# A change to a kernel

A Trainium2 kernel in Tile for eight cores. Each change is traced through the code before it is run; then its result is given, and at the end why.

## The inputs

From the reference program:

~~~python
D_MODEL = 2048
BATCH = 1
SEQ = 512
DEPTH = 1
PLE_DIM = 256
A_HEADS = 16
A_KV_GROUPS = 4
A_REP = A_HEADS // A_KV_GROUPS
HEAD_DIM = 64
A_WIDTH = A_HEADS * HEAD_DIM
A_KV_WIDTH = A_KV_GROUPS * HEAD_DIM
CMP_LEN = 32
CMP_STRIDE = 16
CMP_RATIO = CMP_LEN // CMP_STRIDE
SEL_BLOCK = 64
SEL_TOP_N = 16
WINDOW = 512
Q_BLOCK = 128
FORCE_BONUS = 1000.0
B_WIDTH = D_MODEL // 2
B_GROUPS = 8
B_GROUP_DIM = B_WIDTH // B_GROUPS
B_CHUNK = 128
N_BRANCHES = 2
NEG = -1e30
EPS = 1e-6
IN_SPLITS = [A_WIDTH,
             6 * A_KV_WIDTH,
             3 * A_HEADS,
             A_WIDTH,
             2 * B_WIDTH,
             B_WIDTH,
             N_BRANCHES * D_MODEL]
IN_WIDTH = int(sum(IN_SPLITS))
SPLIT_IDX = [int(c) for c in np.cumsum(IN_SPLITS)[:-1]]
kernel_name = "hybrid_nsa_gmlp_gated_block"
_drawn_inputs = setup_float32
def setup_float32(seed: int = 0) -> dict:
    key = jax.random.key(0)
    ks = jax.random.split(key, 24)
    f32 = jnp.float32
    nrm = lambda k, shape, sc: jax.random.normal(k, shape, f32) * sc
    L = DEPTH
    return {
        "x": nrm(ks[0], (BATCH, SEQ, D_MODEL), 1.0),
        "p": nrm(ks[1], (DEPTH, BATCH, SEQ, PLE_DIM), 1.0),
        "norm_g": 1.0 + nrm(ks[2], (L, D_MODEL), 0.05),
        "w_in": nrm(ks[3], (L, D_MODEL, IN_WIDTH), D_MODEL ** -0.5),
        "cmp_pe_k": nrm(ks[4], (L, CMP_LEN, HEAD_DIM), 0.1),
        "cmp_w1_k": nrm(ks[5], (L, CMP_LEN, HEAD_DIM, HEAD_DIM), (CMP_LEN * HEAD_DIM) ** -0.5),
        "cmp_w2_k": nrm(ks[6], (L, HEAD_DIM, HEAD_DIM), HEAD_DIM ** -0.5),
        "cmp_pe_v": nrm(ks[7], (L, CMP_LEN, HEAD_DIM), 0.1),
        "cmp_w1_v": nrm(ks[8], (L, CMP_LEN, HEAD_DIM, HEAD_DIM), (CMP_LEN * HEAD_DIM) ** -0.5),
        "cmp_w2_v": nrm(ks[9], (L, HEAD_DIM, HEAD_DIM), HEAD_DIM ** -0.5),
        "ln_v_g": 1.0 + nrm(ks[10], (L, B_WIDTH), 0.05),
        "ln_v_b": nrm(ks[11], (L, B_WIDTH), 0.02),
        "sgu_w": nrm(ks[12], (L, B_GROUPS, B_CHUNK, B_CHUNK), B_CHUNK ** -0.5),
        "sgu_b": 1.0 + nrm(ks[13], (L, B_GROUPS, B_CHUNK), 0.05),
        "w_up_a": nrm(ks[14], (L, A_WIDTH, D_MODEL), A_WIDTH ** -0.5),
        "w_up_b": nrm(ks[15], (L, B_WIDTH, D_MODEL), B_WIDTH ** -0.5),
        "w_out": nrm(ks[16], (L, D_MODEL, D_MODEL), D_MODEL ** -0.5),
        "w_ple": nrm(ks[17], (L, PLE_DIM, D_MODEL), PLE_DIM ** -0.5),
        "w_ple_gate": nrm(ks[18], (L, D_MODEL, D_MODEL), D_MODEL ** -0.5),
        "final_g": 1.0 + nrm(ks[19], (D_MODEL,), 0.05),
    }
def setup_float32(seed=0):
    import zlib
    import numpy as np
    out = dict(_drawn_inputs(seed))
    spreads = {}
    factors = {'norm_g': 2.693,
     'cmp_pe_k': 8.0,
     'cmp_w1_k': 4.451,
     'cmp_w2_k': 4.421,
     'cmp_pe_v': 21.044,
     'ln_v_g': 8.0,
     'ln_v_b': 33.621,
     'sgu_b': 6.026}
    for name, (base, spread) in spreads.items():
        noise = np.random.default_rng([zlib.crc32(name.encode()), seed]).standard_normal(out[name].shape)
        drawn = base * np.exp(spread * noise) if base else spread * noise
        out[name] = __import__('jax').numpy.asarray(drawn.astype(out[name].dtype))
    for name, factor in factors.items():
        out[name] = (out[name] * factor).astype(out[name].dtype)
    return out
def setup_inputs():
    return {k: jnp.asarray(v).astype(jnp.bfloat16) for k, v in setup_float32(0).items()}
~~~

## The kernel

This version passes the check below. Lines that stand in the diff are not repeated here, as marked.

~~~python
import numpy as np
from concourse import mybir
import concourse.bass as bass
ALL = ("core_a", "core_b", "hbm")
BF = mybir.dt.bfloat16
F32 = mybir.dt.float32
A = mybir.AluOpType
AF = mybir.ActivationFunctionType
AX = mybir.AxisListType.X
NEG = -1e30
EPS = 1e-6
OQ, OKV, OG, OZA, OUV, OZB, OM = 0, 1024, 2560, 2608, 3632, 5680, 6704
def input_shard_spec():
    return {
        "sgu_w": (None, ALL, None, None),
        "sgu_b": (None, ALL, None),
        "ln_v_g": (None, ALL),
        "ln_v_b": (None, ALL),
        "w_up_a": (None, None, ALL),
        "w_up_b": (None, None, ALL),
        "w_out": (None, None, ALL),
        "w_ple": (None, None, ALL),
        "w_ple_gate": (None, None, ALL),
        "final_g": (ALL,),
    }
def kernel(tc, ins, outs):
    nc = tc.nc
# ... lines 28 to 33 stand in the diff
    with (
        tc.sbuf_pool(name="big", bufs=1) as P,
        tc.sbuf_pool(name="work", bufs=3) as W,
        tc.psum_pool(name="pacc", bufs=3) as PA,
# ... lines 38 to 43 stand in the diff
        kap = pid % 2
        kvoff = OKV + 256 * kap + 64 * (pid // 2)
# ... lines 46 to 94 stand in the diff
        nc.sync.dma_start(out=lnb[:], in_=ins["ln_v_b"][0:1, :].to_broadcast([128, 128]))
        sgw = P.tile([128, 128], BF, name="sgw")
# ... lines 97 to 104 stand in the diff
            nc.gpsimd.memset(t[:], 0.0)
            nc.gpsimd.affine_select(out=t[:], in_=t[:], pattern=[[-1, 128]], compare_op=A.not_equal, fill=1.0, base=0, channel_multiplier=1)
        onesf = P.tile([128, 128], F32, name="onesf")
        nc.gpsimd.memset(onesf[:], 1.0)
        ones1 = P.tile([1, 128], BF, name="ones1")
        nc.gpsimd.memset(ones1[:], 1.0)
        nhalf = P.tile([128, 4], F32, name="nhalf")
        nc.gpsimd.memset(nhalf[:], -0.5)
        D = W.tile([128, 512], F32, name="D", tag="f2", bufs=4)
        nc.gpsimd.iota(D[:], pattern=[[-1, 512]], base=384, channel_multiplier=1, allow_small_or_imprecise_dtypes=True)
        Dc = P.tile([128, 4, 32], F32, name="Dc")
        nc.gpsimd.iota(Dc[:], pattern=[[128, 4], [-16, 32]], base=-31, channel_multiplier=1, allow_small_or_imprecise_dtypes=True)
        rowv = P.tile([128, 4], F32, name="rowv")
        nc.gpsimd.memset(rowv[:], 1.0)
        nc.gpsimd.affine_select(out=rowv[:], in_=rowv[:], pattern=[[128, 4]], compare_op=A.is_ge, fill=0.0, base=-31, channel_multiplier=1)
        nsl = P.tile([128, 2], F32, name="nsl")
        nc.gpsimd.tensor_scalar(nsl[:], sl[:], -1.0, None, A.mult)
        T = P.tile([128, 2, 512], F32, name="T")
        Tc = P.tile([128, 4, 2, 32], F32, name="Tc")
        for h in range(2):
            nc.gpsimd.tensor_scalar(T[:, h, :], D[:], nsl[:, h:h + 1], None, A.mult)
# ... lines 126 to 137 stand in the diff
                inc = cc.remote_dma_broadcast_einops(dst, src, remote_sem=s, repeat=pat)
                cc.wait_inc(s, inc, acquire=[dst])
        with tc.collective(replica_groups=[list(range(8))], shared_outs=[t[:] for t in shared], sems=len(shared)) as cc:
            cur = (cc, iter(cc.sems))
            pg = PT.tile([128, 1024], BF, name="tp")
            nc.tensor.transpose(pg[:, 0:16], g16[:], ident[0:16, 0:16])
# ... lines 144 to 150 stand in the diff
                for c in range(4 * j, 4 * j + 4):
                    tp = PT.tile([128, 1024], BF, name="tp")
                    for i in range(4):
                        nc.tensor.transpose(tp[:, i * 128:(i + 1) * 128], xt[:, i, c * 128:(c + 1) * 128], ident[:])
                    if c % 2 == 0:
                        nc.vector.tensor_scalar(xT[:, c, :], tp[:, 0:512], gT[:, c:c + 1], None, A.mult)
                    else:
                        nc.scalar.activation(xT[:, c, :], tp[:, 0:512], AF.Copy, scale=gT[:, c:c + 1])
# ... lines 159 to 172 stand in the diff
            for i in range(4):
                nc.vector.tensor_scalar(dg[:, i, :], identf[:], r[:, i:i + 1], None, A.mult)
            pR = PS.tile([128, 512], F32, name="s")
# ... lines 176 to 187 stand in the diff
            peT = P.tile([64, 32], F32, name="peT")
            nc.vector.tensor_copy(peT[:], pp[0:64, 0:32])
            kc = P.tile([64, 2, 32, 16], BF, name="kc")
            for hh in range(2):
                nc.gpsimd.tensor_tensor(
                    kc[:, hh, :, :], cT[0:64, :].rearrange("p (n l) -> p n l", l=16),
                    peT[:, 16 * hh:16 * hh + 16].unsqueeze(1).to_broadcast([64, 32, 16]), A.add)
            ph = PS.tile([128, 512], F32, name="s")
            for l in range(32):
                hh, ll = l // 16, l % 16
                nc.tensor.matmul(ph[0:64, 0:31], lhsT=w1[:, l, :], rhs=kc[:, hh, hh:hh + 31, ll], start=(l == 0), stop=(l == 31))
            hid = P.tile([64, 32], BF, name="hid")
            hth = P.tile([64, 32], F32, name="hth")
            nc.scalar.activation(hth[:, 0:31], ph[0:64, 0:31], AF.Tanh, scale=0.5)
# ... lines 202 to 210 stand in the diff
            gs = P.tile([128, 4, 3, 16], F32, name="gs")
            nc.scalar.activation(gs[:].rearrange("p i b h -> p (i b h)"), gp[:, 0:192], AF.Tanh, scale=0.5)
# ... lines 213 to 218 stand in the diff
                    nc.tensor.matmul(pvn[:, i * 128:(i + 1) * 128], lhsT=xT[:, c, i * 128:(i + 1) * 128], rhs=wv[:, c, :], start=(c == 0), stop=(c == 15))
            gv = P.tile([128, 4, 128], F32, name="gv")
            st = P.tile([128, 4, 6], F32, name="st")
            for i in range(4):
# ... lines 223 to 260 stand in the diff
            pcx = P.tile([128, 8, 32], BF, name="pcx")
            nc.scalar.activation(pcx[:], sc[:], AF.Exp)
            sums = P.tile([128, 4, 3, 2], F32, name="sums")
            nc.vector.reduce_sum(sums[:, :, 0, :], pcx[:].rearrange("p (i h) n -> p i h n", h=2), AX)
            ptc = PT.tile([128, 1024], BF, name="tp")
            for a in range(8):
# ... lines 267 to 281 stand in the diff
                nk = (qb + 1) * 128
                pvp = PV.tile([128, 3, 2, 64], F32, name="pv")
                for h in range(2):
# ... lines 285 to 301 stand in the diff
                    for h in range(2):
                        a = b * 2 + h
                        pr = W.tile([128, 512], BF, name="pr", bufs=4)
                        nc.scalar.activation(pr[:, 0:nk], sbs[a][:, 0:nk], AF.Exp, bias=nm[:, a:a + 1],
                                             accum_out=sums[:, qb, 1 + b, h:h + 1])
                        for kb in range(qb + 1):
                            nc.tensor.transpose(tps[:, (h * (qb + 1) + kb) * 128:(h * (qb + 1) + kb + 1) * 128],
                                                pr[:, kb * 128:(kb + 1) * 128], ident[:])
                    prT = W.tile([128, 1024], BF, name="prT", bufs=2)
                    n2 = 2 * nk
                    if b == 0:
                        nc.scalar.copy(prT[:, 0:n2], tps[:, 0:n2])
                    else:
                        nc.vector.tensor_copy(prT[:, 0:n2], tps[:, 0:n2])
# ... lines 316 to 322 stand in the diff
                nc.vector.tensor_mul(co[:], co[:], gsel[:, qb, :, :])
                tm = W.tile([128, 3, 2, 64], F32, name="tm")
                nc.vector.tensor_tensor(tm[:].rearrange("p b h f -> p (b h) f"), pvp[:].rearrange("p b h f -> p (b h) f"),
                                        co[:].rearrange("p b h -> p (b h)").unsqueeze(2).to_broadcast([128, 6, 64]), A.mult)
                oo = W.tile([128, 128], F32, name="oo")
                ob16 = W.tile([128, 128], BF, name="ob16")
                tmf = tm[:].rearrange("p b h f -> p b (h f)")
                nc.gpsimd.tensor_tensor(oo[:], tmf[:, 0, :], tmf[:, 1, :], A.add)
                nc.gpsimd.tensor_tensor(ob16[:], oo[:], tmf[:, 2, :], A.add)
                po = PT.tile([128, 1024], BF, name="tp")
# ... lines 333 to 384 stand in the diff
                for i in range(4):
                    nc.tensor.transpose(tpp[:, c * 512 + i * 128:c * 512 + (i + 1) * 128], pt[:, i, c * 128:(c + 1) * 128], ident[:])
            nc.scalar.activation(pT[:].rearrange("p c t -> p (c t)"), tpp[:], AF.Copy, scale=0.5)
            mT = [P.tile([128, 2, 256], BF, name=f"mT{h}") for h in range(2)]
            for hf in range(2):
                for n in range(2):
                    acc = PA.tile([128, 2, 256], F32, name="acc")
                    for c in range(8):
                        nc.tensor.matmul(acc[:, 1, :], lhsT=wupb[:, c, n * 128:(n + 1) * 128], rhs=oball[:, c, hf * 256:(hf + 1) * 256], start=(c == 0), stop=(c == 7))
                    for c in range(8):
                        nc.tensor.matmul(acc[:, 0, :], lhsT=wupa[:, c, n * 128:(n + 1) * 128], rhs=oaall[hf][:, c, :], start=(c == 0), stop=(c == 7))
                    m1 = W.tile([128, 256], F32, name="m1", tag="f1", bufs=6)
                    m2 = W.tile([128, 256], F32, name="m2", tag="f1", bufs=6)
                    nc.vector.scalar_tensor_tensor(m1[:], tmb[n][:, hf * 256:(hf + 1) * 256], 1.0, acc[:, 1, :], A.add, A.mult)
# ... lines 399 to 405 stand in the diff
            x2T = [P.tile([128, 2, 256], BF, name=f"x2T{h}") for h in range(2)]
            for hf in range(2):
                ma = mall[hf][:].rearrange("p r (n t) -> p (r n) t", n=2)
                for n in range(2):
                    acc = PA.tile([128, 512], F32, name="acc")
                    for i in range(2):
                        nc.tensor.matmul(acc[:, i * 128:(i + 1) * 128], lhsT=xown[:, hf * 2 + i, n * 128:(n + 1) * 128], rhs=ident[:], start=(i == 0), stop=False)
                    for c in range(16):
# ... lines 414 to 419 stand in the diff
                acc = PA.tile([128, 2, 256], F32, name="acc")
                for c in range(2):
                    nc.tensor.matmul(acc[:, 1, :], lhsT=pT[:, c, i * 128:(i + 1) * 128], rhs=wple[:, c, :], start=(c == 0), stop=(c == 1))
                for c in range(16):
                    nc.tensor.matmul(acc[:, 0, :], lhsT=xa[:, c, ii * 128:(ii + 1) * 128], rhs=wog[:, 16 + c, :], start=(c == 0), stop=(c == 15))
                px = PT.tile([128, 1024], BF, name="tp")
                for n in range(2):
                    nc.tensor.transpose(px[:, n * 128:(n + 1) * 128], x2T[hf][:, n, ii * 128:(ii + 1) * 128], ident[:])
                tg = W.tile([128, 256], F32, name="tg", tag="f1", bufs=6)
                nc.scalar.activation(tg[:], acc[:, 0, :], AF.Tanh, scale=0.5)
                y = W.tile([128, 256], F32, name="y", tag="f1", bufs=6)
                nc.vector.scalar_tensor_tensor(y[:], tg[:], 1.0, acc[:, 1, :], A.add, A.mult)
                x3 = W.tile([128, 256], F32, name="x3", tag="f1", bufs=6)
                nc.vector.tensor_add(x3[:], y[:], px[:, 0:256])
                fs = P.tile([128, 258], BF, name=f"fs{i}")
                sq = W.tile([128, 256], F32, name="sq", tag="f1", bufs=6)
                ss = W.tile([128, 1], F32, name="ss")
                nc.scalar.activation(sq[:], x3[:], AF.Square, accum_out=ss[:])
                nc.vector.tensor_copy(fs[:, 256:257], ss[:])
# ... lines 439 to 450 stand in the diff
~~~

## The check

Each version is built for the chip and then run in the instruction-level simulator with its race detector on. The run must end, and the outputs must be finite and agree with the reference within bounds. A version can fail by a data race, a semaphore race, a deadlock, NaN or inf, wrong values, a read of memory that it has not written, or a refusal by the build. The simulator fills memory that was never written with NaN and refuses most reads of bytes that still belong to an earlier tile. Tile gives a tile its slot at its first write; tiles of one tag take their slots in the order in which the code first writes them, while other ready work may be reordered; a deadlock over slots is found when the kernel is built.

## Change 1, to the kernel above

~~~diff
--- before.py
+++ after.py
@@ -28,6 +28,7 @@
     ds = bass.ds
     pid = nc.sync.partition_id()
     pid_v = nc.vector.partition_id()
+    pid_g = nc.gpsimd.partition_id()
     slopes = np.array([[2.0 ** (-(r + 0.5)), 2.0 ** (-(r + 1.0))] for r in range(8)], dtype=np.float32)
     slope_tab = nc.inline_tensor(slopes, name="slope_tab")
     w_in = ins["w_in"]
@@ -38,6 +39,7 @@
         tc.psum_pool(name="ptr", bufs=2) as PT,
         tc.psum_pool(name="ps", bufs=2) as PS,
         tc.psum_pool(name="pv", bufs=1) as PV,
+        tc.manual_schedule(engines={mybir.EngineType.SP}),
     ):
         xt = P.tile([128, 4, 2048], BF, name="xt", tag="x16")
         wkv = P.tile([128, 16, 240], BF, name="wkv", tag="w8", bufs=2)
@@ -46,49 +48,33 @@
         win3 = lambda off, n: w_in[0, :, ds(off, n)].rearrange("(c p) f -> p c f", p=128)
         g16 = P.tile([16, 128], BF, name="g16")
         nc.scalar.dma_start(out=g16[:], in_=ins["norm_g"][0, :].rearrange("(c p) -> c p", p=128))
+        sl = P.tile([128, 2], F32, name="sl")
+        nc.gpsimd.dma_start(out=sl[:], in_=slope_tab[ds(pid_g, 1), :].to_broadcast([128, 2]))
         xsrc = ins["x"][0].rearrange("(i p) f -> p i f", p=128)
+        kvsrc = w_in[0, :, ds(kvoff, 1536)].rearrange("(c p) (b f) -> p c b f", p=128, f=512)[:, :, :, 0:64]
         for j in range(4):
             nc.sync.dma_start(out=xt[:, :, j * 512:(j + 1) * 512], in_=xsrc[:, :, j * 512:(j + 1) * 512])
+            for b, o in ((0, 0), (2, 64), (1, 128)):
+                nc.sync.dma_start(out=wkv[:, 4 * j:4 * j + 4, o:o + 64], in_=kvsrc[:, 4 * j:4 * j + 4, b, :])
             if j == 0:
-                for b in range(3):
-                    nc.sync.dma_start(out=wkv[:, :, 64 * b:64 * b + 64], in_=win3(kvoff + 512 * b, 64))
                 nc.sync.dma_start(out=wkv[:, :, 192:240], in_=win3(OG, 48))
         def wload(name, off, n):
-            t = P.tile([128, 16, n], BF, name=name, tag="w4" if n == 128 else "w8", bufs=3 if n == 128 else 2)
-            nc.sync.dma_start(out=t[:], in_=win3(off, n))
-            return t
-        wv = wload("wv", OUV + 1024 + 128 * pid, 128)
+            t = P.tile([128, 16, n], BF, name=name, tag="w4" if n == 128 else "w8", bufs=5 if n == 128 else 2)
+            return t, nc.sync.dma_start(out=t[:], in_=win3(off, n))
+        wma, _ = wload("wma", OM + 256 * pid, 256)
         w1 = P.tile([64, 32, 64], BF, name="w1")
         w2 = P.tile([64, 64], BF, name="w2")
         pe = P.tile([32, 64], BF, name="pe")
-        for dst, nm, rr in ((w1, "cmp_w1_", "l d e -> d l e"), (w2, "cmp_w2_", None), (pe, "cmp_pe_", None)):
-            for k, s in ((0, "k"), (1, "v")):
-                src = ins[nm + s][0]
+        for dst, nm, rr in ((pe, "cmp_pe_", None), (w1, "cmp_w1_", "l d e -> d l e"), (w2, "cmp_w2_", None)):
+            for k, sx in ((0, "k"), (1, "v")):
+                src = ins[nm + sx][0]
                 if rr:
                     src = src.rearrange(rr)
                 nc.sync.dma_start(out=dst[:], in_=src, cond=(kap == k))
-        wq = wload("wq", OQ + 128 * pid, 128)
-        wu = wload("wu", OUV + 128 * pid, 128)
-        wzb = wload("wzb", OZB + 128 * pid, 128)
-        wza = wload("wza", OZA + 128 * pid, 128)
-        wma = wload("wma", OM + 256 * pid, 256)
-        wmb = wload("wmb", OM + 2048 + 256 * pid, 256)
-        def wload2(name, c):
-            t = P.tile([128, c, 256], BF, name=name + "_sb", **(dict(tag="w4", bufs=3) if c == 8 else {}))
-            nc.sync.dma_start(out=t[:], in_=ins[name][0].rearrange("(c p) f -> p c f", p=128))
-            return t
-        wupb = wload2("w_up_b", 8)
-        wupa = wload2("w_up_a", 8)
-        wog = P.tile([128, 32, 256], BF, name="wog", tag="x16")
-        nc.sync.dma_start(out=wog[:, 0:16, :], in_=ins["w_out"][0].rearrange("(c p) f -> p c f", p=128))
-        wple = wload2("w_ple", 2)
-        nc.sync.dma_start(out=wog[:, 16:32, :], in_=ins["w_ple_gate"][0].rearrange("(c p) f -> p c f", p=128))
-        xown = P.tile([128, 4, 256], BF, name="xown")
-        nc.sync.dma_start(out=xown[:], in_=ins["x"][0, :, ds(256 * pid, 256)].rearrange("(i p) f -> p i f", p=128))
-        pt = P.tile([128, 4, 256], BF, name="pt")
-        nc.sync.dma_start(out=pt[:], in_=ins["p"][0, 0].rearrange("(i p) f -> p i f", p=128))
-        sl = P.tile([128, 2], F32, name="sl")
-        nc.sync.dma_start(out=sl[:], in_=slope_tab[ds(pid, 1), :].to_broadcast([128, 2]))
+        wq, wq_dma = wload("wq", OQ + 128 * pid, 128)
+        wv, _ = wload("wv", OUV + 1024 + 128 * pid, 128)
+        wu, _ = wload("wu", OUV + 128 * pid, 128)
+        wzb, _ = wload("wzb", OZB + 128 * pid, 128)
         lng = P.tile([128, 128], BF, name="lng")
         lnb = P.tile([128, 128], BF, name="lnb")
         nc.sync.dma_start(out=lng[:], in_=ins["ln_v_g"][0:1, :].to_broadcast([128, 128]))
@@ -97,8 +83,24 @@
         nc.sync.dma_start(out=sgw[:], in_=ins["sgu_w"][0, 0])
         sgb = P.tile([1, 4, 128], BF, name="sgb")
         nc.sync.dma_start(out=sgb[:], in_=ins["sgu_b"][0:1, 0:1, :].to_broadcast([1, 4, 128]))
+        wza, _ = wload("wza", OZA + 128 * pid, 128)
+        wmb, _ = wload("wmb", OM + 2048 + 256 * pid, 256)
+        def wload2(name, c):
+            t = P.tile([128, c, 256], BF, name=name + "_sb", **(dict(tag="w4", bufs=5) if c == 8 else {}))
+            nc.sync.dma_start(out=t[:], in_=ins[name][0].rearrange("(c p) f -> p c f", p=128))
+            return t
+        wupb = wload2("w_up_b", 8)
+        wupa = wload2("w_up_a", 8)
+        xown = P.tile([128, 4, 256], BF, name="xown")
+        nc.sync.dma_start(out=xown[:], in_=ins["x"][0, :, ds(256 * pid, 256)].rearrange("(i p) f -> p i f", p=128))
+        pt = P.tile([128, 4, 256], BF, name="pt")
+        nc.sync.dma_start(out=pt[:], in_=ins["p"][0, 0].rearrange("(i p) f -> p i f", p=128))
+        wple = wload2("w_ple", 2)
+        wog = P.tile([128, 32, 256], BF, name="wog", tag="x16")
+        nc.sync.dma_start(out=wog[:, 0:16, :], in_=ins["w_out"][0].rearrange("(c p) f -> p c f", p=128))
+        nc.sync.dma_start(out=wog[:, 16:32, :], in_=ins["w_ple_gate"][0].rearrange("(c p) f -> p c f", p=128))
         fg = P.tile([128, 256], BF, name="fg")
-        nc.sync.dma_start(out=fg[:], in_=ins["final_g"].unsqueeze(0).to_broadcast([128, 256]) if hasattr(ins["final_g"], "unsqueeze") else ins["final_g"][:].unsqueeze(0).to_broadcast([128, 256]))
+        nc.sync.dma_start(out=fg[:], in_=ins["final_g"][:].unsqueeze(0).to_broadcast([128, 256]))
         ident = P.tile([128, 128], BF, name="ident")
         identf = P.tile([128, 128], F32, name="identf")
         for t in (ident, identf):
@@ -126,12 +128,13 @@
             nc.gpsimd.affine_select(out=T[:, h, :], in_=T[:, h, :], pattern=[[-1, 512]], compare_op=A.is_ge, fill=NEG, base=384, channel_multiplier=1)
             nc.gpsimd.tensor_scalar(Tc[:, :, h, :], Dc[:], nsl[:, h:h + 1], None, A.mult)
             nc.gpsimd.affine_select(out=Tc[:, :, h, :], in_=Tc[:, :, h, :], pattern=[[128, 4], [-16, 32]], compare_op=A.is_ge, fill=NEG, base=-31, channel_multiplier=1)
-        kvall = P.tile([64, 8, 1056], BF, name="kvall", tag="kvall")
+        kvall = P.tile([128, 8, 512], BF, name="kvall")
+        call = P.tile([64, 8, 32], BF, name="call")
         stall = P.tile([128, 8, 24], F32, name="stall")
         oball = P.tile([128, 8, 512], BF, name="oball")
         oaall = [P.tile([128, 8, 256], BF, name=f"oaall{h}") for h in range(2)]
         mall = [P.tile([128, 8, 512], BF, name=f"mall{h}") for h in range(2)]
-        shared = [kvall, stall, oball, *oaall, *mall]
+        shared = [kvall, call, stall, oball, *oaall, *mall]
         def gather(dst, src, pat="R p f -> S p R f"):
                 cc, slot = cur
                 s = next(slot)
@@ -144,7 +147,8 @@
             gT = P.tile([128, 16], F32, name="gT")
             nc.vector.tensor_copy(gT[:], pg[:, 0:16])
             xT = P.tile([128, 16, 512], BF, name="xT", tag="xT")
-            stats = P.tile([128, 4, 4, 6], F32, name="stats")
+            stats = P.tile([128, 2, 4, 6], F32, name="stats")
+            ssq = P.tile([128, 2, 4], F32, name="ssq")
             kvA = PA.tile([128, 512], F32, name="acc")
             kvB = PA.tile([128, 512], F32, name="acc")
             for j in range(4):
@@ -159,14 +163,18 @@
                 for c in range(4 * j, 4 * j + 4):
                     nc.tensor.matmul(kvA[:], lhsT=wkv[:, c, 0:128], rhs=xT[:, c, :], start=(c == 0), stop=(c == 15))
                     nc.tensor.matmul(kvB[0:112, :], lhsT=wkv[:, c, 128:240], rhs=xT[:, c, :], start=(c == 0), stop=(c == 15))
-                for i in range(4):
+                for i in range(2):
                     nc.vector.bn_stats(stats[:, i, j, :], xt[:, i, j * 512:(j + 1) * 512])
-            mv = P.tile([128, 4, 2], F32, name="mv")
-            for i in range(4):
+                    jk = W.tile([128, 512], F32, name="jk", tag="f2", bufs=4)
+                    nc.scalar.activation(jk[:], xt[:, 2 + i, j * 512:(j + 1) * 512], AF.Square, accum_out=ssq[:, i, j:j + 1])
+            mv = P.tile([128, 2, 2], F32, name="mv")
+            for i in range(2):
                 nc.vector.bn_aggr(mv[:, i, :], stats[:, i, :, :])
             ms = P.tile([128, 4], F32, name="ms")
-            nc.vector.tensor_mul(ms[:], mv[:, :, 0], mv[:, :, 0])
-            nc.vector.scalar_tensor_tensor(ms[:], ms[:], EPS, mv[:, :, 1], A.add, A.add)
+            nc.vector.tensor_mul(ms[:, 0:2], mv[:, :, 0], mv[:, :, 0])
+            nc.vector.scalar_tensor_tensor(ms[:, 0:2], ms[:, 0:2], EPS, mv[:, :, 1], A.add, A.add)
+            nc.vector.reduce_sum(ms[:, 2:4], ssq[:], AX)
+            nc.vector.tensor_scalar(ms[:, 2:4], ms[:, 2:4], 1.0 / 2048, EPS, A.mult, A.add)
             r = P.tile([128, 4], F32, name="r")
             nc.gpsimd.tensor_tensor(r[:], ms[:], nhalf[:], A.pow)
             dg = W.tile([128, 4, 128], F32, name="dg", tag="f2", bufs=4)
@@ -176,12 +184,14 @@
             nc.tensor.matmul(pR[:], lhsT=onesf[:], rhs=dg[:].rearrange("p i f -> p (i f)"), start=True, stop=True)
             R = P.tile([128, 512], F32, name="R")
             nc.vector.tensor_copy(R[:], pR[:])
-            kvp = P.tile([64, 1056], BF, name="kvp")
+            kvp = P.tile([128, 512], BF, name="kvp")
+            cp = P.tile([64, 32], BF, name="cp")
             cT = W.tile([128, 512], F32, name="cT", tag="f2", bufs=4)
             gl = W.tile([128, 512], F32, name="gl", tag="f2", bufs=4)
+            nc.vector.tensor_mul(kvp[64:128, :], kvA[64:128, :], R[64:128, :])
+            nc.vector.tensor_mul(kvp[0:64, :], kvB[0:64, :], R[0:64, :])
+            gather(kvall[:], kvp[:])
             nc.vector.tensor_mul(cT[0:64, :], kvA[0:64, :], R[0:64, :])
-            nc.vector.tensor_mul(kvp[:, 0:512], kvA[64:128, :], R[64:128, :])
-            nc.vector.tensor_mul(kvp[:, 512:1024], kvB[0:64, :], R[0:64, :])
             nc.vector.tensor_mul(gl[64:112, :], kvB[64:112, :], R[64:112, :])
             pp = PT.tile([128, 1024], BF, name="tp")
             nc.tensor.transpose(pp[0:64, 0:32], pe[:], ident[0:32, 0:32])
@@ -202,9 +212,34 @@
             nc.vector.scalar_tensor_tensor(hid[:, 0:31], hth[:, 0:31], 1.0, ph[0:64, 0:31], A.add, A.mult)
             pc = PS.tile([128, 512], F32, name="s")
             nc.tensor.matmul(pc[0:64, 0:31], lhsT=w2[:], rhs=hid[:, 0:31], start=True, stop=True)
-            nc.vector.memset(kvp[:, 1024:1056], 0.0)
-            nc.vector.tensor_scalar(kvp[:, 1024:1055], pc[0:64, 0:31], 0.5, None, A.mult)
-            gather(kvall[:], kvp[:])
+            nc.vector.memset(cp[:], 0.0)
+            nc.vector.tensor_scalar(cp[:, 0:31], pc[0:64, 0:31], 0.5, None, A.mult)
+            gather(call[:], cp[:])
+            def proj(wt, lo, n=128):
+                acc = PA.tile([128, 512], F32, name="acc")
+                for c in range(16):
+                    nc.tensor.matmul(acc[:], lhsT=wt[:, c, lo:lo + n], rhs=xT[:, c, :], start=(c == 0), stop=(c == 15))
+                return acc
+            def silu2(wt, name, scale):
+                acc = proj(wt, 0)
+                z = W.tile([128, 512], F32, name=name + "z", tag="f2", bufs=4)
+                nc.vector.tensor_mul(z[:], acc[:], R[:])
+                t = W.tile([128, 512], F32, name=name + "t", tag="f2", bufs=4)
+                nc.scalar.activation(t[:], z[:], AF.Tanh, scale=0.5)
+                o = P.tile([128, 512], BF, name=name + "o")
+                nc.vector.scalar_tensor_tensor(o[:], t[:], 1.0, z[:], A.add, A.mult)
+                return o
+            def merge_gates(wt, nm_):
+                ts = []
+                for n in range(2):
+                    acc = proj(wt, n * 128)
+                    z = W.tile([128, 512], F32, name="mz", tag="f2", bufs=4)
+                    nc.vector.tensor_mul(z[:], acc[:], R[:])
+                    t = P.tile([128, 512], BF, name=f"tm{nm_}{n}")
+                    nc.scalar.activation(t[:], z[:], AF.Tanh, scale=0.5)
+                    ts.append(t)
+                return ts
+            tma = merge_gates(wma, "a")
             gp = PS.tile([128, 512], F32, name="s")
             for i in range(4):
                 nc.tensor.transpose(gp[:, i * 48:(i + 1) * 48], gl[64:112, i * 128:(i + 1) * 128], identf[64:112, 64:112])
@@ -213,6 +248,11 @@
             gsel = P.tile([128, 4, 3, 2], F32, name="gsel")
             nc.vector.tensor_scalar(gsel[:], gs[:, :, :, ds(2 * pid_v, 2)], 1.0, None, A.add)
             nc.vector.tensor_tensor(gsel[:, :, 0, :], gsel[:, :, 0, :], rowv[:].unsqueeze(2).to_broadcast([128, 4, 2]), A.mult)
+            aq = proj(wq, 0)
+            qT = [P.tile([128, 512], BF, name=f"qT{h}") for h in range(2)]
+            for h in range(2):
+                for o in range(2):
+                    nc.vector.scalar_tensor_tensor(qT[h][64 * o:64 * o + 64, :], aq[64 * h:64 * h + 64, :], 0.125, R[64 * h:64 * h + 64, :], A.mult, A.mult)
             pvn = PA.tile([128, 512], F32, name="acc")
             for i in range(4):
                 for c in range(16):
@@ -223,38 +263,28 @@
                 nc.scalar.activation(gv[:, i, :], pvn[:, i * 128:(i + 1) * 128], AF.Gelu_apprx_tanh, scale=r[:, i:i + 1])
                 nc.vector.bn_stats(st[:, i, :], gv[:, i, :])
             gather(stall[:], st[:].rearrange("p i s -> p (i s)"))
-            def proj(wt, lo, n=128):
-                acc = PA.tile([128, 512], F32, name="acc")
-                for c in range(16):
-                    nc.tensor.matmul(acc[:], lhsT=wt[:, c, lo:lo + n], rhs=xT[:, c, :], start=(c == 0), stop=(c == 15))
-                return acc
-            aq = proj(wq, 0)
-            qT = P.tile([128, 512], BF, name="qT")
-            nc.vector.scalar_tensor_tensor(qT[:], aq[:], 0.125, R[:], A.mult, A.mult)
-            kx = P.tile([128, 1056], BF, name="kx")
-            vx = P.tile([64, 1056], BF, name="vx")
+            kx = P.tile([128, 512], BF, name="kx")
+            vx = P.tile([128, 512], BF, name="vx")
+            cx = P.tile([64, 2, 32], BF, name="cx")
             ksl = (pid_v // 2) * 2
-            nc.vector.tensor_copy(kx[0:64, :], kvall[:, ds(ksl, 1), :].rearrange("p a f -> p (a f)"))
-            nc.vector.tensor_copy(kx[64:128, :], kvall[:, ds(ksl, 1), :].rearrange("p a f -> p (a f)"))
+            nc.vector.tensor_copy(kx[:], kvall[:, ds(ksl, 1), :].rearrange("p a f -> p (a f)"))
             nc.vector.tensor_copy(vx[:], kvall[:, ds(ksl + 1, 1), :].rearrange("p a f -> p (a f)"))
+            nc.vector.tensor_copy(cx[:], call[:, ds(ksl, 2), :])
             ptv = PT.tile([128, 1024], BF, name="tp")
-            for b in range(8):
-                nc.tensor.transpose(ptv[:, b * 64:(b + 1) * 64], vx[:, b * 128:(b + 1) * 128], ident[0:64, 0:64])
-            nc.tensor.transpose(ptv[0:32, 512:576], vx[:, 1024:1056], ident[0:64, 0:64])
-            vn = P.tile([128, 8, 64], BF, name="vn")
+            for b in range(4):
+                nc.tensor.transpose(ptv[:, b * 128:(b + 1) * 128], vx[:, b * 128:(b + 1) * 128], ident[:])
+            nc.tensor.transpose(ptv[0:32, 512:576], cx[:, 1, :], ident[0:64, 0:64])
+            vn = P.tile([128, 4, 128], BF, name="vn")
             vc = P.tile([32, 64], BF, name="vc")
             nc.vector.tensor_copy(vn[:].rearrange("p b f -> p (b f)"), ptv[:, 0:512])
             nc.vector.tensor_copy(vc[:], ptv[0:32, 512:576])
-            psc = [PS.tile([128, 512], F32, name="s") for h in range(2)]
-            for h in range(2):
-                for qb in range(4):
-                    o = qb * 32
-                    nc.tensor.matmul(psc[h][:, o:o + 32], lhsT=qT[64 * h:64 * h + 64, qb * 128:(qb + 1) * 128],
-                                     rhs=kx[64 * h:64 * h + 64, 1024:1056], start=True, stop=True)
+            psc = PS.tile([128, 512], F32, name="s")
+            for qb in range(4):
+                for h in range(2):
+                    o = (qb * 2 + h) * 32
+                    nc.tensor.matmul(psc[:, o:o + 32], lhsT=qT[h][0:64, qb * 128:(qb + 1) * 128], rhs=cx[:, 0, :], start=True, stop=True)
             sc = P.tile([128, 8, 32], F32, name="sc")
-            for h in range(2):
-                nc.vector.tensor_add(sc[:].rearrange("p (a h) n -> p a h n", h=2)[:, :, h, :],
-                                     psc[h][:, 0:128].rearrange("p (a n) -> p a n", n=32), Tc[:, :, h, :])
+            nc.vector.tensor_add(sc[:].rearrange("p a n -> p (a n)"), psc[:, 0:256], Tc[:].rearrange("p a h n -> p (a h n)"))
             mc = P.tile([128, 8], F32, name="mc")
             nc.vector.reduce_max(mc[:], sc[:], AX)
             nc.vector.tensor_tensor(sc[:], sc[:], mc[:].unsqueeze(2).to_broadcast([128, 8, 32]), A.subtract)
@@ -267,15 +297,40 @@
                 nc.tensor.transpose(ptc[0:32, a * 128:(a + 1) * 128], pcx[:, a, :], ident[:])
             pcT = P.tile([32, 8, 128], BF, name="pcT")
             nc.scalar.copy(pcT[:].rearrange("p a n -> p (a n)"), ptc[0:32, :])
-            def silu2(wt, name, scale):
-                acc = proj(wt, 0)
-                z = W.tile([128, 512], F32, name=name + "z", tag="f2", bufs=4)
-                nc.vector.tensor_mul(z[:], acc[:], R[:])
-                t = W.tile([128, 512], F32, name=name + "t", tag="f2", bufs=4)
-                nc.scalar.activation(t[:], z[:], AF.Tanh, scale=0.5)
-                o = P.tile([128, 512], BF, name=name + "o")
-                nc.vector.scalar_tensor_tensor(o[:], t[:], 1.0, z[:], A.add, A.mult)
-                return o
+            au = proj(wu, 0)
+            uu = W.tile([128, 512], F32, name="uu", tag="f2", bufs=4)
+            nc.vector.tensor_mul(uu[:], au[:], R[:])
+            gu = W.tile([128, 512], F32, name="gu", tag="f2", bufs=4)
+            nc.scalar.activation(gu[:], uu[:], AF.Gelu_apprx_tanh)
+            zsb = silu2(wzb, "zb", 1.0)
+            uz = P.tile([128, 512], BF, name="uz")
+            nc.gpsimd.tensor_tensor(uz[:], gu[:], zsb[:], A.mult)
+            lmv = P.tile([128, 4, 2], F32, name="lmv")
+            stp = P.tile([128, 4, 8, 6], F32, name="stp")
+            nc.vector.tensor_copy(stp[:], stall[:].rearrange("p r (i s) -> p i r s", s=6))
+            for i in range(4):
+                nc.vector.bn_aggr(lmv[:, i, :], stp[:, i, :, :])
+            rs = P.tile([128, 4], F32, name="rs")
+            nc.vector.tensor_scalar(rs[:], lmv[:, :, 1], EPS, None, A.add)
+            nc.gpsimd.tensor_tensor(rs[:], rs[:], nhalf[:], A.pow)
+            vh = P.tile([128, 4, 128], F32, name="vh")
+            for i in range(4):
+                nc.vector.tensor_scalar(vh[:, i, :], gv[:, i, :], lmv[:, i, 0:1], rs[:, i:i + 1], A.subtract, A.mult)
+            vb = P.tile([128, 4, 128], BF, name="vb")
+            nc.gpsimd.tensor_tensor(vh[:], vh[:], lng[:].unsqueeze(1).to_broadcast([128, 4, 128]), A.mult)
+            nc.gpsimd.tensor_tensor(vb[:], vh[:], lnb[:].unsqueeze(1).to_broadcast([128, 4, 128]), A.add)
+            nc.gpsimd.affine_select(out=sgw[:], in_=sgw[:], pattern=[[-1, 128]], compare_op=A.is_ge, fill=0.0, base=0, channel_multiplier=1)
+            pw = PT.tile([128, 1024], BF, name="tp")
+            nc.tensor.transpose(pw[:, 0:128], sgw[:], ident[:])
+            wsT = P.tile([128, 128], BF, name="wsT")
+            nc.vector.tensor_copy(wsT[:], pw[:, 0:128])
+            psv = PA.tile([128, 512], F32, name="acc")
+            nc.tensor.matmul(psv[:], lhsT=ones1[:], rhs=sgb[:].rearrange("p i f -> p (i f)"), start=True, stop=False)
+            for i in range(4):
+                nc.tensor.matmul(psv[:, i * 128:(i + 1) * 128], lhsT=vb[:, i, :], rhs=wsT[:], start=False, stop=(i == 3))
+            obT = P.tile([128, 512], BF, name="obT")
+            nc.vector.scalar_tensor_tensor(obT[:], psv[:], 0.25, uz[:], A.mult, A.mult)
+            gather(oball[:], obT[:])
             zsa = silu2(wza, "za", 1.0)
             oaT = P.tile([128, 512], BF, name="oaT")
             for qb in range(4):
@@ -285,17 +340,17 @@
                     nc.tensor.matmul(pvp[:, 0, h, :], lhsT=pcT[:, qb * 2 + h, :], rhs=vc[:], start=True, stop=True)
                 nm = W.tile([128, 4], F32, name="nm")
                 mx = W.tile([128, 4], F32, name="mx")
-                sbs = []
-                for b in range(2):
-                    for h in range(2):
+                sbs = [None] * 4
+                for h in range(2):
+                    for b in range(2):
                         s = PS.tile([128, 512], F32, name="s")
-                        nc.tensor.matmul(s[:, 0:nk], lhsT=qT[64 * h:64 * h + 64, qb * 128:(qb + 1) * 128],
-                                         rhs=kx[64 * h:64 * h + 64, b * 512:b * 512 + nk], start=True, stop=True)
+                        nc.tensor.matmul(s[:, 0:nk], lhsT=qT[h][64 * b:64 * b + 64, qb * 128:(qb + 1) * 128],
+                                         rhs=kx[64 * b:64 * b + 64, 0:nk], start=True, stop=True)
                         sb = W.tile([128, 512], F32, name="sb", bufs=4)
                         a = b * 2 + h
                         nc.vector.tensor_tensor_reduce(sb[:, 0:nk], s[:, 0:nk], T[:, h, (3 - qb) * 128:512], 1.0, -3e38,
                                                        A.add, A.max, mx[:, a:a + 1])
-                        sbs.append(sb)
+                        sbs[a] = sb
                 nc.vector.tensor_scalar(nm[:], mx[:], -1.0, None, A.mult)
                 for b in range(2):
                     tps = PT.tile([128, 1024], BF, name="tp")
@@ -316,7 +371,7 @@
                     for h in range(2):
                         for kb in range(qb + 1):
                             o = (h * (qb + 1) + kb) * 128
-                            nc.tensor.matmul(pvp[:, 1 + b, h, :], lhsT=prT[:, o:o + 128], rhs=vn[:, b * 4 + kb, :],
+                            nc.tensor.matmul(pvp[:, 1 + b, h, :], lhsT=prT[:, o:o + 128], rhs=vn[:, kb, 64 * b:64 * b + 64],
                                              start=(kb == 0), stop=(kb == qb))
                 co = W.tile([128, 3, 2], F32, name="co")
                 nc.vector.reciprocal(co[:], sums[:, qb, :, :])
@@ -333,52 +388,10 @@
                 nc.tensor.transpose(po[:, 0:128], ob16[:], ident[:])
                 nc.vector.scalar_tensor_tensor(oaT[:, qb * 128:(qb + 1) * 128], po[:, 0:128], 0.125,
                                                zsa[:, qb * 128:(qb + 1) * 128], A.mult, A.mult)
-            au = proj(wu, 0)
-            uu = W.tile([128, 512], F32, name="uu", tag="f2", bufs=4)
-            nc.vector.tensor_mul(uu[:], au[:], R[:])
-            gu = W.tile([128, 512], F32, name="gu", tag="f2", bufs=4)
-            nc.scalar.activation(gu[:], uu[:], AF.Gelu_apprx_tanh)
-            zsb = silu2(wzb, "zb", 1.0)
-            uz = P.tile([128, 512], BF, name="uz")
-            nc.gpsimd.tensor_tensor(uz[:], gu[:], zsb[:], A.mult)
-            lmv = P.tile([128, 4, 2], F32, name="lmv")
-            stp = P.tile([128, 4, 8, 6], F32, name="stp")
-            nc.vector.tensor_copy(stp[:], stall[:].rearrange("p r (i s) -> p i r s", s=6))
-            for i in range(4):
-                nc.vector.bn_aggr(lmv[:, i, :], stp[:, i, :, :])
-            rs = P.tile([128, 4], F32, name="rs")
-            nc.vector.tensor_scalar(rs[:], lmv[:, :, 1], EPS, None, A.add)
-            nc.gpsimd.tensor_tensor(rs[:], rs[:], nhalf[:], A.pow)
-            vh = P.tile([128, 4, 128], F32, name="vh")
-            for i in range(4):
-                nc.vector.tensor_scalar(vh[:, i, :], gv[:, i, :], lmv[:, i, 0:1], rs[:, i:i + 1], A.subtract, A.mult)
-            vb = P.tile([128, 4, 128], BF, name="vb")
-            nc.gpsimd.tensor_tensor(vh[:], vh[:], lng[:].unsqueeze(1).to_broadcast([128, 4, 128]), A.mult)
-            nc.gpsimd.tensor_tensor(vb[:], vh[:], lnb[:].unsqueeze(1).to_broadcast([128, 4, 128]), A.add)
-            nc.gpsimd.affine_select(out=sgw[:], in_=sgw[:], pattern=[[-1, 128]], compare_op=A.is_ge, fill=0.0, base=0, channel_multiplier=1)
-            pw = PT.tile([128, 1024], BF, name="tp")
-            nc.tensor.transpose(pw[:, 0:128], sgw[:], ident[:])
-            wsT = P.tile([128, 128], BF, name="wsT")
-            nc.vector.tensor_copy(wsT[:], pw[:, 0:128])
-            psv = PA.tile([128, 512], F32, name="acc")
-            nc.tensor.matmul(psv[:], lhsT=ones1[:], rhs=sgb[:].rearrange("p i f -> p (i f)"), start=True, stop=False)
-            for i in range(4):
-                nc.tensor.matmul(psv[:, i * 128:(i + 1) * 128], lhsT=vb[:, i, :], rhs=wsT[:], start=False, stop=(i == 3))
-            obT = P.tile([128, 512], BF, name="obT")
-            nc.vector.scalar_tensor_tensor(obT[:], psv[:], 0.25, uz[:], A.mult, A.mult)
-            gather(oball[:], obT[:])
-            for hf in range(2):
-                gather(oaall[hf][:], oaT[:, hf * 256:(hf + 1) * 256])
-            tm4 = []
-            for wt, nm_ in ((wmb, "b"), (wma, "a")):
-                for n in range(2):
-                    acc = proj(wt, n * 128)
-                    z = W.tile([128, 512], F32, name="mz", tag="f2", bufs=4)
-                    nc.vector.tensor_mul(z[:], acc[:], R[:])
-                    t = P.tile([128, 512], BF, name=f"tm{nm_}{n}")
-                    nc.scalar.activation(t[:], z[:], AF.Tanh, scale=0.5)
-                    tm4.append(t)
-            tmb, tma = tm4[0:2], tm4[2:4]
+                if qb % 2 == 1:
+                    hf = qb // 2
+                    gather(oaall[hf][:], oaT[:, hf * 256:(hf + 1) * 256])
+            tmb = merge_gates(wmb, "b")
             pT = P.tile([128, 2, 512], BF, name="pT")
             tpp = PT.tile([128, 1024], BF, name="tp")
             for c in range(2):
@@ -399,7 +412,7 @@
                     nc.vector.scalar_tensor_tensor(m2[:], tma[n][:, hf * 256:(hf + 1) * 256], 1.0, acc[:, 0, :], A.add, A.mult)
                     nc.vector.tensor_add(mT[hf][:, n, :], m1[:], m2[:])
                 gather(mall[hf][:], mT[hf][:].rearrange("p n t -> p (n t)"))
-        x2all = P.tile([128, 2, 8, 512], BF, name="x2all", tag="kvall")
+        x2all = P.tile([128, 2, 8, 512], BF, name="x2all")
         fin = P.tile([128, 4, 8, 258], BF, name="fin", tag="xT")
         with tc.collective(replica_groups=[list(range(8))], shared_outs=[x2all[:], fin[:]], sems=6) as cc:
             cur = (cc, iter(cc.sems))
@@ -414,6 +427,15 @@
                         nc.tensor.matmul(acc[:, 0:256], lhsT=wog[:, c, n * 128:(n + 1) * 128], rhs=ma[:, c, :], start=False, stop=(c == 15))
                     nc.scalar.copy(x2T[hf][:, n, :], acc[:, 0:256])
                 gather(x2all[:, hf, :, :], x2T[hf][:].rearrange("p n t -> p (n t)"))
+            def finish(i):
+                tot = W.tile([128, 1], F32, name="tot")
+                nc.vector.reduce_sum(tot[:], fin[:, i, :, 256:258], mybir.AxisListType.XY)
+                nc.vector.tensor_scalar(tot[:], tot[:], 1.0 / 2048, EPS, A.mult, A.add)
+                fr = W.tile([128, 1], F32, name="fr")
+                nc.gpsimd.tensor_tensor(fr[:], tot[:], nhalf[:, 0:1], A.pow)
+                ot = P.tile([128, 8, 256], BF, name="ot", tag="w4", bufs=3)
+                nc.vector.tensor_scalar(ot[:], fin[:, i, :, 0:256], fr[:, 0:1], None, A.mult)
+                nc.sync.dma_start(out=outs[0][0, i * 128:(i + 1) * 128, :], in_=ot[:].rearrange("p r f -> p (r f)"))
             for i in range(4):
                 hf, ii = i // 2, i % 2
                 xa = x2all[:, hf, :, :].rearrange("p r (n t) -> p (r n) t", n=2)
@@ -439,12 +461,6 @@
                 nc.vector.tensor_tensor(fs[:, 257:258], ss[:], fs[:, 256:257], A.subtract)
                 nc.vector.tensor_mul(fs[:, 0:256], x3[:], fg[:])
                 gather(fin[:, i, :, :], fs[:])
-            for i in range(4):
-                tot = W.tile([128, 1], F32, name="tot")
-                nc.vector.reduce_sum(tot[:], fin[:, i, :, 256:258], mybir.AxisListType.XY)
-                nc.vector.tensor_scalar(tot[:], tot[:], 1.0 / 2048, EPS, A.mult, A.add)
-                fr = W.tile([128, 1], F32, name="fr")
-                nc.gpsimd.tensor_tensor(fr[:], tot[:], nhalf[:, 0:1], A.pow)
-                ot = P.tile([128, 8, 256], BF, name="ot", tag="w4", bufs=3)
-                nc.vector.tensor_scalar(ot[:], fin[:, i, :, 0:256], fr[:, 0:1], None, A.mult)
-                nc.sync.dma_start(out=outs[0][0, i * 128:(i + 1) * 128, :], in_=ot[:].rearrange("p r f -> p (r f)"))
+                if i:
+                    finish(i - 1)
+            finish(3)
~~~

### Trace

1. The diff, hunk by hunk.
- `pid_g` added on GpSimd; `tc.manual_schedule` fixes the SP order.
- `sl` now loads from the GpSimd queue. `wkv` loads in quarters through `kvsrc`, with column order b0, b2, b1.
- `wload` returns a pair; tag `w4` goes from `bufs=3` to `bufs=5`; the load order changes.
- `kvall` becomes `[128, 8, 512]`, and a new `call` `[64, 8, 32]` appears. `shared` has one more entry, so one more semaphore.
- RMS statistics: rows 0 and 1 by `bn_stats`, rows 2 and 3 by ScalarE Square through `jk` (tag `f2`) and `ssq`.
- `kvp` becomes `[128, 512]`, with `cp` `[64, 32]` and two gathers. `proj`, `silu2` and the merge gates move earlier.
- `qT` becomes two tiles; `kx`, `vx`, `vn` and `psc` are reshaped, and `cx` is added.
- The branch-B block moves before attention; the `oaall` gathers move into the `qb` loop.
- `x2all` loses `tag="kvall"`. `finish(i)` is interleaved, its `ot` still saying `tag="w4", bufs=3`.

2. Is the `kvsrc` slice in bounds and equal to the old columns? The largest `kvoff` is 1024 + 256 + 192 = 1472, and 1472 + 1536 = 3008, below `IN_WIDTH` 10800. Column (b, f) is `kvoff + 512*b + f`, as before. The j trips write chunks 0:4, 4:8, 8:12 and 12:16, and the three offsets 0, 64, 128 plus 192:240 fill all 240 columns. Closed.

3. Does the new column order reach the right branch? `kvA` rows 64:128 hold b2 and `kvB` rows 0:64 hold b1. `kvp[64:128]` takes `kvA[64:128]` and `kvp[0:64]` takes `kvB[0:64]`. Scores read `kx[64 * b:64 * b + 64, 0:nk]`: loop b=0 reads source b1, loop b=1 reads source b2. The old code had source b1 at columns 0:512 and source b2 at 512:1024, read in the same loop order. Values come from `vn[:, kb, 64 * b:64 * b + 64]`, the transpose of the same split. Consistent.

4. Statistics: `ssq[:, i, j:j+1]` is written for i 0..1 and j 0..3, so all 8 columns are written before `reduce_sum(ms[:, 2:4], ssq[:], AX)`. That gives the sum of squares over 2048, then `1.0 / 2048` and EPS. Rows 0:2 use mean² + var + EPS. Same quantity; all four columns of `ms` are written before the `pow`.

5. `qT[h]` is written for o=0 and o=1, both 64-row halves, from `aq[64h:64h+64]` with `R` at the same rows. The compressed product uses `qT[h][0:64]` against `cx[:, 0, :]`, 64 rows each. `psc` column `(qb * 2 + h) * 32` matches `Tc` flattened as (a h n), 256 columns. `cx` takes `call` slots `ksl` and `ksl + 1`, k then v, and `cp` is memset before its 31 columns are written. Shapes and values close.

6. PSUM: 3 + 2 + 2 + 1 = 8 one-bank slots, unchanged. `ptv` uses 576 of 1024 bf16 columns. The eight score outputs in `psc` are disjoint columns, each one matmul with start and stop, so clearing bits harms no open sum.

7. Could the fixed SP order deadlock? Tag `w8`: `wkv`, `wma`, then `wmb` waits for the `kvA`/`kvB` matmuls, whose inputs (`xt`, `wkv`) were loaded earlier. Tag `w4`: `wq`, `wv`, `wu`, `wzb`, `wza` take five slots; `wupb` waits for `proj(wq, 0)` and `wupa` for the `pvn` matmuls. Those need `xT`, their weights and `acc` slots, freed by local reads of `kvA`, `kvB` and the two `wma` products; no gather is among them. `wog` waits for the last reader of `xt`, also local. No cycle in the printed lines.

8. Tag `f2`, four slots: `D`, eight `jk`, `dg`, `cT`, `gl`, `mz`, `mz`, `uu`, `gu`, `zbz`, `zbt`, and so on. `D` ends after the two `T` writes, which need only `sl`. `cT` ends at `kc`, `gl` at the `gp` transposes, `uu` at `gu`. While `uz` waits, `gu`, `zbz` and `zbt` hold three slots. No wait points forward.

9. Semaphores: the gathers are `kvall`, `call`, `stall`, `oball`, two `oaall`, two `mall` = 8, equal to `len(shared)`. The second collective has 2 + 4 = 6. Each takes its own slot from `cur`. Closed.

10. Space, because growth is large: `w4` adds 2 × 4096 = 8192 B, and `kvall`/`x2all` go from one 16896 B slot to 8192 + 16384, with 512 for `call`. Bytes per partition, pool `P`:
- `x16` 16384, `w8` 16384, `w4` 20480: 53248.
- `w1` 4096, `w2` 128, `pe` 128, `g16` 256, `xown` 2048, `pt` 2048, `wple` 1024: 9728.
- `lng`, `lnb`, `sgw` 768, `sgb` 1024, `fg` 512, `ident`/`identf` 768, `onesf` 512, `ones1` 256, `Dc` 512, `T` 4096, `Tc` 1024: 9472.
- `kvall` 8192, `call` 512, `stall` 768, `oball` 8192, `oaall` 8192, `mall` 16384: 42240.
- `xT`/`fin` 16512, `x2all` 16384: 32896.
- `R` 2048, `kvp` 1024, `kc` 2048, `peT`, `hth`, `hid`, `cp` 384, `gs` 768, `qT` 2048, `gv` 2048, `stats` 192: 10560.
- `kx`, `vx`, `vn` 3072, `cx`, `vc` 256, `sc` 1024, `pcx` 512, `pcT` 2048: 6912.
- `uz` 1024, `stp` 768, `vh` 2048, `vb` 1024, `wsT` 256, `obT` 1024, `zbo`/`zao` 2048, `oaT` 1024: 9216.
- `tma`/`tmb` 4096, `pT` 2048, `mT` 2048, `x2T` 2048, `fs0..3` 2064: 12304.
Sum 186576, small statistics tiles left out.

11. Pool `W`: `f2` 8192, `f1` 6144, `sb` 8192, `pr` 4096, `prT` 4096, `tm` 4608, `oo` 1536, `ob16` 768: 37632. Total 224208 B, at least 218.9 KiB. The Trainium skill's SBUF page gives 224 KiB active per partition and about 208 KiB (212992 B) usable after the DMA-descriptor scratch. The total is over by about 11,400 B.

12. Does the count agree with the passing code? Going back: −8192 (`w4`), −8192 (`kvall`, `call`, `x2all` to one slot), −1024 (`qT`), +1024 (`kvp` and `cp` to 2112), +2048 (`kx`, `vx`, `cx` to 4224), +192 (`stats`). That gives 210064 B, under about 212,800 by about 2,700, so the old kernel fits that limit and the new one does not. Could partition packing save it? The same SBUF rules reserve a tile's bytes on all 128 partitions, so `w1`, `kc`, `pcT` and `sgb` count in full. Distinct names in `P` without a `tag=` have separate tags, so early ones such as `kvall` do not lend their bytes to `x2all` now that the shared tag is gone.

13. Remaining: `ot` asks `bufs=3` on a tag opened with 5. Whether the builder objects is not shown, so nothing rests on it. `finish(i - 1)` reads `fin[:, i - 1]`, gathered one trip earlier, and `finish(3)` follows the last gather. Sound.

14. Weighing: dataflow, banks, semaphores and SP order close. The one fault is space: about 219 KiB of slots against about 208 KiB usable, met at the build on every schedule. The remaining doubt is whether the build's limit is the full 224 KiB, under which the total would fit. The forecast is a refusal for lack of SBUF space.

Verdict before the run: the build refuses it (chance of passing: 34 in 100).

### Result

The version was refused by the build.

~~~text
AssertionError: In a pool, same tags must have the same bufs, align_bytes and offset, but bufs 3 != 5 or align_bytes 32 != 32 or offset None != None for w4
~~~

## Trying a fix

Step 13 named this mismatch but rested nothing on it. In the message, 3 is the request of `ot` in `finish`; 5 is what `wload` and `wload2` give tag `w4`. Change 1 raised only those two; `ot` must also say 5. No other printed tag disagrees.

~~~diff
--- before.py
+++ after.py
@@ -434,5 +434,5 @@
                 fr = W.tile([128, 1], F32, name="fr")
                 nc.gpsimd.tensor_tensor(fr[:], tot[:], nhalf[:, 0:1], A.pow)
-                ot = P.tile([128, 8, 256], BF, name="ot", tag="w4", bufs=3)
+                ot = P.tile([128, 8, 256], BF, name="ot", tag="w4", bufs=5)
                 nc.vector.tensor_scalar(ot[:], fin[:, i, :, 0:256], fr[:, 0:1], None, A.mult)
                 nc.sync.dma_start(out=outs[0][0, i * 128:(i + 1) * 128, :], in_=ot[:].rearrange("p r f -> p (r f)"))
~~~

All printed `w4` requests then say 5. `ot` is 4096 B, the size of the weight tiles, so the patch adds no bytes, and its slots come free from earlier local matmuls. The open risk is the total of steps 10 to 12: about 224208 B plus small tiles, over about 212,800 B but under 229376 B. The refusal came before any space message, so which limit the build applies is untested; that keeps the chance near even. Chance of passing: 48 in 100.

The patched version was refused by the build.

~~~text
ValueError: Not enough space for pool "work" with 37.3125 kb per partition, max_allocated=0 in MemoryType.SB. There was 24.84375 kb per partition left
Pool allocated at kernel.py:37
~~~

### A second try, on top of the first

The tag refusal is gone; a space fault that it hid now shows, as steps 10 to 12 counted. Pool `work` asks 37.3125 kb: step 11's 37632 B plus six small names, 576 B, is 38208 B. Only 24.84375 kb, 25440 B, is left by `big`, so 12768 B are missing. Change 1 grew `w4` by 8192 B and unshared `x2all`, another 8192 B with `call`. Restoring its old tag saves only 8192 B. Both halves of `x2all` are 8192 B, the size of `kvall` and of `oball`, whose last reads are in the first collective: the copies to `kx` and `vx`, and the `acc[:, 1, :]` matmuls. Two tiles, one on each tag, save 16384 B and keep the five `w4` slots. `mall` is left alone: the matmuls that read it feed the `x2all` gathers.

~~~diff
--- before.py
+++ after.py
@@ -129,8 +129,8 @@
             nc.gpsimd.tensor_scalar(Tc[:, :, h, :], Dc[:], nsl[:, h:h + 1], None, A.mult)
             nc.gpsimd.affine_select(out=Tc[:, :, h, :], in_=Tc[:, :, h, :], pattern=[[128, 4], [-16, 32]], compare_op=A.is_ge, fill=NEG, base=-31, channel_multiplier=1)
-        kvall = P.tile([128, 8, 512], BF, name="kvall")
+        kvall = P.tile([128, 8, 512], BF, name="kvall", tag="kvall")
         call = P.tile([64, 8, 32], BF, name="call")
         stall = P.tile([128, 8, 24], F32, name="stall")
-        oball = P.tile([128, 8, 512], BF, name="oball")
+        oball = P.tile([128, 8, 512], BF, name="oball", tag="oball")
         oaall = [P.tile([128, 8, 256], BF, name=f"oaall{h}") for h in range(2)]
         mall = [P.tile([128, 8, 512], BF, name=f"mall{h}") for h in range(2)]
@@ -413,7 +413,7 @@
                     nc.vector.tensor_add(mT[hf][:, n, :], m1[:], m2[:])
                 gather(mall[hf][:], mT[hf][:].rearrange("p n t -> p (n t)"))
-        x2all = P.tile([128, 2, 8, 512], BF, name="x2all")
+        x2all = [P.tile([128, 8, 512], BF, name=f"x2all{h}", tag=tg_) for h, tg_ in enumerate(("kvall", "oball"))]
         fin = P.tile([128, 4, 8, 258], BF, name="fin", tag="xT")
-        with tc.collective(replica_groups=[list(range(8))], shared_outs=[x2all[:], fin[:]], sems=6) as cc:
+        with tc.collective(replica_groups=[list(range(8))], shared_outs=[x2all[0][:], x2all[1][:], fin[:]], sems=6) as cc:
             cur = (cc, iter(cc.sems))
             x2T = [P.tile([128, 2, 256], BF, name=f"x2T{h}") for h in range(2)]
@@ -427,5 +427,5 @@
                         nc.tensor.matmul(acc[:, 0:256], lhsT=wog[:, c, n * 128:(n + 1) * 128], rhs=ma[:, c, :], start=False, stop=(c == 15))
                     nc.scalar.copy(x2T[hf][:, n, :], acc[:, 0:256])
-                gather(x2all[:, hf, :, :], x2T[hf][:].rearrange("p n t -> p (n t)"))
+                gather(x2all[hf][:], x2T[hf][:].rearrange("p n t -> p (n t)"))
             def finish(i):
                 tot = W.tile([128, 1], F32, name="tot")
@@ -439,5 +439,5 @@
             for i in range(4):
                 hf, ii = i // 2, i % 2
-                xa = x2all[:, hf, :, :].rearrange("p r (n t) -> p (r n) t", n=2)
+                xa = x2all[hf][:].rearrange("p r (n t) -> p (r n) t", n=2)
                 acc = PA.tile([128, 2, 256], F32, name="acc")
                 for c in range(2):
~~~

Saving 16384 B against 12768 B missing leaves 3616 B spare. Each half keeps its shape, gather and reader, and the second collective still takes six semaphores. Its buffers now also wait for the local `oball` matmuls, as `fin` already waits for readers of `xT`; none of these waits on the second collective, so no cycle appears. What remains is a slot deadlock or a race in the reordered kernel, never yet reached by a run, or an `x2all` use in a left-out line. Chance of passing: 66 in 100.

The patched version passed the check.

The run confirms that both refusals are gone together: `w4` is consistent and pool `work` fits. It tested the second try's four hunks, six changed lines, on top of the `ot` line, which the run before had shown not to be enough alone. The patched version was not run on a chip. The patch cures both faults for the check and keeps the five `w4` slots; it gives up separate bytes for the two halves of `x2all`, which now reuse those of `kvall` and `oball`.

## Why change 1 failed

The first refusal rests on a rule that its message prints: in a pool, tiles of one tag must have the same `bufs`, `align_bytes` and `offset`. Before the change all users of the tag passed `bufs=3`.

The second rests on space: the pools open together must fit in the bytes of each partition, and a slot is counted whether or not its tile is in use. The Trainium skill's SBUF page puts the usable part at about 208 KiB. By the trace's count the old kernel fitted because `x2all` shared the slot of `kvall` and `w4` had three slots.

On a chip. The build refuses this version, so no program exists and nothing reaches a chip.

The trace in hindsight. The forecast of a refusal for lack of space named a real fault, but not the one that the build met first. Step 13 quoted the line behind the first message and then set it aside with "nothing rests on it".

Step 14's "The one fault is space" is false, since the unequal `bufs` are a fault too. The count of steps 10 to 12 was borne out once that line was mended: the build then refused pool `work` for space. It also settles step 14's doubt, because under a limit of the full 224 KiB the pools would have fitted.

To carry over. When a change alters `bufs`, `align_bytes` or `offset` for a pool tag, find every tile of that tag in the pool, including tiles in code that was only moved, and check that all of them carry the same values. Then add up the pools again, since the first refusal can hide one for space.
